# A change to a kernel

A Trainium2 kernel in raw Bass. Each change is traced through the code before it is run; then its result is given, and at the end why.

## The inputs

From the reference program:

~~~python
D_MODEL = 1024
BATCH = 1
SEQ = 512
DEPTH = 1
CHUNK = 64
HEAD_DIM = 64
D_RWKV = 512
D_ATT = 512
D_MIX = D_RWKV + D_ATT
N_RWKV_HEADS = D_RWKV // HEAD_DIM
N_ATT_HEADS = D_ATT // HEAD_DIM
LORA_W = 64
LORA_A = 64
N_LEFT_CHUNKS = 8
BAND = (N_LEFT_CHUNKS + 1) * CHUNK
REL_CLIP = 128
N_REL = CHUNK + REL_CLIP
RMS_EPS = 1e-6
GN_EPS = 64e-5
D_SHIFT = 4 * D_RWKV + LORA_W + LORA_A
D_IN = D_SHIFT + 4 * D_ATT
D_MIX_2 = D_MODEL
SSD_WIDTH = D_MIX_2 // 2
SSD_HEAD_DIM = 64
SSD_HEADS = SSD_WIDTH // SSD_HEAD_DIM
SSD_GROUPS = 2
SSD_STATE = 128
SSD_CONV = 4
SSD_CHUNK = 128
ATTN_WIDTH = D_MIX_2 // 4
ATTN_HEAD_DIM = 64
ATTN_HEADS = ATTN_WIDTH // ATTN_HEAD_DIM
ATTN_BLOCK = 128
CONV_WIDTH = D_MIX_2 - SSD_WIDTH - ATTN_WIDTH
CONV_KERNEL = 31
XBC_WIDTH = SSD_WIDTH + 2 * SSD_GROUPS * SSD_STATE
D_IN_2 = SSD_WIDTH + XBC_WIDTH + SSD_HEADS + 3 * ATTN_WIDTH + ATTN_HEADS + 2 * CONV_WIDTH
N_EXPERT_GROUPS = 4
EXPERTS_PER_GROUP = 8
TOP_K = 2
D_EXPERT = 512
def setup_inputs(seed=0):
    out = dict(first_inputs(seed))
    for name, value in second_inputs(seed + 1).items():
        if name != "x":
            out[name + "_2"] = value
    return out
def setup_inputs(seed=0):
    import zlib
    import numpy as np
    out = dict(_drawn_inputs(seed))
    spreads = {}
    factors = {'b_ada': 3.905,
     'w2': 4.417,
     'k_k': 8.0,
     'k_a': 5.31,
     'lnx_g': 4.336,
     'lnx_b': 8.0,
     'q_norm_g': 8.0,
     'k_norm_g': 8.0,
     'rel_bias': 5.151,
     'norm_mix_g_2': 6.496,
     'ssd_conv_b_2': 7.637,
     'ssd_d_2': 200.0,
     'ssd_norm_g_2': 7.919,
     'fox_f_bias_2': 3.531,
     'fox_norm_g_2': 8.0,
     'cm_conv_b_2': 8.0,
     'cm_ln_g_2': 8.0,
     'cm_ln_b_2': 8.0,
     'norm_ffn_g_2': 5.35,
     'b_router_group_2': 8.0,
     'b_router_expert_2': 8.0,
     'final_norm_g_2': 22.637}
    for name, (base, spread) in spreads.items():
        noise = np.random.default_rng([zlib.crc32(name.encode()), seed]).standard_normal(out[name].shape)
        drawn = base * np.exp(spread * noise) if base else spread * noise
        out[name] = jnp.asarray(drawn.astype(out[name].dtype))
    for name, factor in factors.items():
        out[name] = (out[name] * factor).astype(out[name].dtype)
    return out
~~~

## The kernel

This version passes the check below. Parts that the changes do not touch are left out, as marked.

~~~python
import concourse.bass as bass
from concourse import mybir
from contextlib import ExitStack
P = 128
SEQ, DM = 512, 1024
TT = SEQ // P
KD = DM // P
HD = 64
PAIRS = 4
D_RWKV = 512
N_REL = 192
REL_CLIP, REL_BACK = 128, 63
# ... lines 13 to 19 left out
COLS = [("c", KD), ("c_2", KD), ("norm_g", KD), ("norm_mix_g_2", KD), ("norm_ffn_g_2", KD),
# ... lines 21 to 23 left out
        ("fox_norm_g_2", 2), ("cm_conv_w_2", 2 * CONV_K), ("cm_conv_b_2", 2), ("cm_ln_g_2", 2),
        ("cm_ln_b_2", 2), ("dtf_bias", 1), ("ssd_a_log_2", 1)]
COL_AT, _n = {}, 0
for _name, _w in COLS:
    COL_AT[_name] = _n
    _n += _w
NCOLS = _n
def pack_columns(inputs):
    import numpy as np
    out = np.zeros((P, NCOLS), np.float32)
    for name, w in COLS:
        at = COL_AT[name]
# ... lines 36 to 60 left out
def build_program(nc, A):
    fp32, i32, u32 = mybir.dt.float32, mybir.dt.int32, mybir.dt.uint32
    ALU, ACT, AX = mybir.AluOpType, mybir.ActivationFunctionType, mybir.AxisListType
    MUL, ADD, SUB, MAX, MIN = ALU.mult, ALU.add, ALU.subtract, ALU.max, ALU.min
    V, S, G, T = nc.vector, nc.scalar, nc.gpsimd, nc.tensor
    ctx = ExitStack()
    with ctx:
        def sb(name, shape, dt=fp32):
            return ctx.enter_context(nc.sbuf_tensor(name, shape, dt))
        def sem(name):
            return ctx.enter_context(nc.semaphore(name))
        X = sb("X", [P, TT, DM])
        hT = sb("hT", [P, KD, SEQ])
        yT = sb("yT", [P, KD, SEQ])
        cols = sb("cols", [P, NCOLS])
# ... lines 76 to 84 left out
            def take(self, *shape):
                n = 1
                for d in shape:
                    n *= d
                assert self.at + n <= 36864, (self.at, n)
                a = arena[:, self.at:self.at + n]
                self.at += n
                if len(shape) == 2:
                    a = a.rearrange("p (a b) -> p a b", b=shape[1])
                elif len(shape) == 3:
                    a = a.rearrange("p (a b c) -> p a b c", b=shape[1], c=shape[2])
                return a
        def col(name, k=0):
            return cols[:, COL_AT[name] + k:COL_AT[name] + k + 1]
# ... lines 99 to 115 left out
        def plan(name, by):
            if name in held:
                b = held[name]
                free_banks[0].append(b)
            else:
                b = free_bank()
            bank_of.append(b)
            bank_before.append(last_on[b])
            last_on[b] = len(fills)
            fill_at[name] = len(fills)
            fills.append((name, by))
# ... lines 127 to 239 left out
        for t, half in OUT0:
# ... lines 241 to 284 left out
        plan(("cvar",), "act")
        plan(("st", 2), "dve")
        for i in range(4):
# ... lines 288 to 296 stand in the diff
        plan(("slots",), "dve")
        plan(("places",), "dve")
        given = {"act": {}, "dve": {}}
# ... lines 300 to 307 left out
            def done(self, ins):
                self.n += 1
                ins.then_inc(self.sem, 1)
                self.eng.wait_ge(self.sem, self.n)
        def fill(name, ahead=0):
            n = pe_next[0] + ahead
            assert fills[n][0] == name, (fills[n], name)
            if bank_before[n] is not None:
                old, by = fills[bank_before[n]]
                T.wait_ge(emptied[by], given[by][old])
            return banks[bank_of[n]]
# ... lines 319 to 327 left out
        def take(eng, name):
            eng.wait_ge(filled, fill_at[name] + 1)
            return banks[bank_of[fill_at[name]]]
# ... lines 331 to 389 left out
        s_modst, s_modld = sem("mod_stored"), sem("mod_then_decay_sums_loaded")
# ... lines 391 to 414 left out
        bias = ph2.take(8, 512)
# ... lines 416 to 460 left out
        s_m1free = sem("conv_and_fox_buffers_free")
# ... lines 462 to 473 left out
        xn = yT[:, :, :].rearrange("p k t -> p (k t)").rearrange("p (t d) -> p t d", d=DM)
# ... lines 475 to 477 left out
        CH = lambda c: slice(c * P, (c + 1) * P)
        def sp_block1(sp):
            sp.dma_start(cols[:, :], A["cols"]).then_inc(s_cols, 16)
# ... lines 481 to 511 left out
            sp.wait_ge(s_m1free, 1)
# ... lines 513 to 515 left out
        def pool_block1(eng):
# ... lines 517 to 573 left out
            def mod_cols(i, at):
                eng.dma_start(modc[i], mod_dram[at:at + DM].rearrange("(p k) -> p k", k=KD)).then_inc(s_modld, 16)
# ... lines 576 to 599 left out
            for b in range(step):
                src = bass.AP(er_dram.tensor, 127 - b, [[ERL - step, COPIES], [COPIES * ERL, 8], [1, 512]])
                eng.dma_start(bias[b::step, :, :], src).then_inc(s_biasld, 16)
# ... lines 603 to 605 left out
            done(G.memset(bias[0:64, :, 448:512], -NEG))
            eng.sem_inc(s_const, 1)
        def act_norm(i):
# ... lines 609 to 611 left out
            act.done(S.activation(rstd, ss, ACT.Ln, scale=1.0 / DM, bias=eps_rms))
            act.done(S.activation(rstd, rstd, ACT.Exp, scale=-0.5))
# ... lines 614 to 616 left out
        def act_norm_tile(i, t, junk):
            S.wait_ge(s_blk1, TT * (i - 1) + t + 1)
            act.done(S.activation(junk, X[:, t, :], ACT.Square, accum_out=ss[:, t:t + 1]))
            act.done(S.activation(rstd[:, t:t + 1], ss[:, t:t + 1], ACT.Ln, scale=1.0 / DM, bias=eps_rms))
            act.done(S.activation(rstd[:, t:t + 1], rstd[:, t:t + 1], ACT.Exp, scale=-0.5))
            S.sem_inc(s_sq_rows, 1)
        def act_hT_tile(i, t):
            bank = take(S, ("hT", i, t, 1))
            for j in range(4):
                k = 4 + j
                last = S.activation(hT[:, k, CH(t)], bank[:, CH(j)], ACT.Identity, scale=AB[i][:, k:k + 1],
                                    bias=modc[2 * i][:, k:k + 1])
# ... lines 629 to 644 left out
        def dve_hT_tile(i, t):
            bank = take(V, ("hT", i, t, 0))
            for k in range(4):
                last = V.tensor_scalar(hT[:, k, CH(t)], bank[:, CH(k)], AB[i][:, k:k + 1], modc[2 * i][:, k:k + 1], MUL, ADD)
            empty(V, "dve", last, ("hT", i, t, 0))
        def pe_hT_tile(i, t):
            T.wait_ge(s_xn, NORM0 + TT * (i - 1) + t + 1)
            for half in range(2):
                bank = fill(("hT", i, t, half))
                for j in range(4):
                    last = T.transpose(bank[:, CH(j)], xn_tiles[i - 1][t][:, 4 * half + j::KD], ident[:, :])
                full(last)
        def pe_out_part(i, t, half, bank, ks, first, last):
            for m, k in enumerate(ks):
                ins = T.matmul(bank[:, :], yT[:, k, CH(t)], w_outs[i][:, k, 512 * half:512 * half + 512],
                               start=first and not m, stop=last and m == len(ks) - 1)
            if last:
                full(ins)
# ... lines 663 to 727 left out
        def gram_low(p):
            two = []
# ... lines 730 to 739 left out
        def gram_up(p, j, i, src):
            two = [fill(("gram", p, h, j), h) for h in range(2)]
# ... lines 742 to 756 left out
        def pe_block1(eng):
# ... lines 758 to 934 left out
            def scores(p, t):
# ... lines 936 to 938 left out
                two = [fill(("score", p, t, h), h) for h in range(2)]
# ... lines 940 to 1025 left out
        def act_block1(eng):
# ... lines 1027 to 1042 left out
            for k in range(1, KD, 2):
                bank = take(S, ("hT", 0, k))
                empty(S, "act", S.activation(hT[:, k, :], bank[:, :], ACT.Identity, scale=AB[0][:, k:k + 1],
                                             bias=modc[0][:, k:k + 1]), ("hT", 0, k))
# ... lines 1047 to 1068 left out
            def decay_exp(p):
                eng.wait_ge(s_dec, p + 1)
                S.activation(t_exc, t_exc, ACT.Exp)
                S.activation(fcol[p % 2][:, 0:3], fcol[p % 2][:, 0:3], ACT.Exp)
                S.activation(t_inv, t_cum, ACT.Exp, scale=-1.0)
                act.done(S.activation(t_cum, t_cum, ACT.Exp))
                eng.sem_inc(s_exps, 1)
# ... lines 1076 to 1092 left out
            for p in range(PAIRS):
# ... lines 1094 to 1101 left out
                for i in range(2):
                    for h in range(2):
                        two = b3(take(S, ("gram", p, h, 1 + i))[:, :], 256)
# ... lines 1105 to 1173 left out
            def probs_exp(i, t):
                n = (t + 1) * P
                for h in range(2):
                    u = 2 * (i % 2) + h
                    eng.wait_ge(s_smax, 2 * i + h + 1)
                    act.done(S.activation(sc[:, u, 0:n], sc[:, u, 0:n], ACT.Exp, scale=-1.0, bias=nmx[:, u:u + 1],
# ... lines 1180 to 1191 left out
            act_sigmoid(("agate", 0), (aegs[:, 0, :], None))
            for i, (p, t) in enumerate(STEPS_A):
# ... lines 1194 to 1205 left out
                if t == 3 and p + 1 < PAIRS:
                    act_sigmoid(("agate", p + 1), (aegs[:, (p + 1) % 2, :], None))
# ... lines 1208 to 1214 left out
        def act_sigmoid(name, *tiles):
            sig_at[name] = len(sig_at) + 1
            S.wait_ge(s_sig_in, sig_at[name])
            for e, _ in tiles:
                last = S.activation(e, e, ACT.Ln)
            act.done(last)
            for e, bias in tiles:
                last = S.activation(e, e, ACT.Exp, scale=-1.0, bias=bias) if bias is not None else S.activation(e, e, ACT.Exp, scale=-1.0)
            act.done(last)
            S.sem_inc(s_sig, 1)
        def dve_clamp(name, *tiles):
            sig_clamped[0] += 1
            assert sig_at[name] == sig_clamped[0], name
            for e in tiles:
                last = V.tensor_scalar(e, e, 1.0e18, 1.0, MIN, ADD)
            dve.done(last)
            V.sem_inc(s_sig_in, 1)
        def dve_sigmoid(name):
            V.wait_ge(s_sig, sig_at[name])
# ... lines 1234 to 1247 left out
        def dve_block1(eng):
            eng.wait_ge(s_cols, 16)
            V.tensor_scalar(negw0, cols[:, COL_AT["w0"]:COL_AT["w0"] + 4], -1.0, None, MUL)
            V.tensor_scalar(nega0, cols[:, COL_AT["a0"]:COL_AT["a0"] + 4], -1.0, None, MUL)
            V.tensor_scalar(omka, cols[:, COL_AT["k_a"]:COL_AT["k_a"] + 4], -1.0, 1.0, MUL, ADD)
            V.tensor_scalar(kk1024, cols[:, COL_AT["k_k"]:COL_AT["k_k"] + 4], 1024.0, None, MUL)
            V.tensor_scalar(qneg8, col("q_norm_g"), -HD ** -0.5, None, MUL)
            eng.wait_ge(s_cact_exp, 1)
            silu_into(cact, cact, cols[:, 0:2 * KD])
# ... lines 1257 to 1266 left out
            def shift(name, item, out, mu):
                wait_emptied(eng, name)
                dve.done(V.tensor_tensor(out, raw[:, item % 2, 0:512], raw[:, item % 2, 1:513], SUB))
# ... lines 1270 to 1272 left out
            def proj_shift(p, n):
                j = PROJ_ORDER[n]
                shift(("proj", p, j), 1 + 4 * p + n, gsh[:, p % 2, :] if j == 3 else sh[:, j, :], col("mu_shift", 4 * j + p))
# ... lines 1276 to 1282 left out
            def decays(p):
                dve_sigmoid(("decay", p))
                dve.done(V.tensor_tensor_scan(t_cum, scan_mask, t_ld, 0.0, MUL, SUB))
                cum3 = b3(t_cum)
                dve.done(V.tensor_copy(midf, cum3[:, :, 63]))
                dve.done(V.tensor_tensor(cum3, cum3, midf.rearrange("p (c o) -> p c o", o=1).to_broadcast([P, TT, P]), SUB))
# ... lines 1289 to 1291 left out
            def bonus_in(p):
                dve.done(V.tensor_scalar(t_k2, t_a, col("k_a", p), omka[:, p:p + 1], MUL, ADD))
                dve.done(V.tensor_tensor(t_k2, t_k2, k_, MUL))
                dve.done(V.scalar_tensor_tensor(t_bonus[p % 2], r_, col("r_k", p), t_k2, MUL, MUL))
# ... lines 1296 to 1314 left out
            def pair_out(p):
                dve_sigmoid(("gate", p))
                dve.done(V.tensor_tensor(t_g, t_g, gsh[:, p % 2, :], MUL))
                eng.wait_ge(s_rn, SQUARE["out", p])
                dve.done(V.scalar_tensor_tensor(t_y, t_y, col("lnx_g", p), t_yn, MUL, MUL))
                dve.done(V.scalar_tensor_tensor(t_y, t_y, col("lnx_b", p), t_bonus[p % 2], ADD, ADD))
                dve.done(V.tensor_tensor(yT[:, p, :], t_y, t_g, MUL))
                eng.sem_inc(s_pair, 1)
            shift(("wa",), 0, TW, col("mu_shift", 16))
# ... lines 1324 to 1353 left out
            for p in range(PAIRS):
# ... lines 1355 to 1365 left out
                for i in range(2):
                    for h in range(2):
                        two = b3(take(V, ("gram", p, h, 1 + i))[:, :], 256)
                        m = 4 * h + 2 * i
                        last = V.tensor_copy(LTc[r, m:m + 2, :], two[r, :, r])
# ... lines 1371 to 1423 left out
            def qk_normed(p):
                eng.wait_ge(s_arn, 2 * p + 2)
                V.scalar_tensor_tensor(qns[:, p % 2, :], aq[:, 0, :], qneg8, asq[:, 0, :], MUL, MUL)
                dve.done(V.scalar_tensor_tensor(kns[:, p % 2, :], aq[:, 1, :], col("k_norm_g"), asq[:, 1, :], MUL, MUL))
# ... lines 1428 to 1431 left out
            def gate_made(p):
                dve_sigmoid(("agate", p))
                dve.done(V.tensor_tensor(aegs[:, p % 2, :], aegs[:, p % 2, :], aq[:, 2, :], MUL))
                eng.sem_inc(s_aegate, 1)
            def scores(i, p, t):
                n = (t + 1) * P
                for h in range(2):
# ... lines 1439 to 1441 left out
                    empty(V, "dve", V.tensor_tensor_reduce(
                        out=sc[:, u, 0:n], in0=bank[:, 0:n], in1=bias[:, 2 * p + h, 512 - n:512], scale=1.0,
                        scalar=3.0e38, op0=ADD, op1=MIN, accum_out=nmx[:, u:u + 1]), name)
                    eng.sem_inc(s_smax, 1)
            def probs(i, t):
                n = (t + 1) * P
                both = slice(2 * (i % 2), 2 * (i % 2) + 2)
                eng.wait_ge(s_pexp, 2 * i + 2)
                dve.done(V.reciprocal(rrec[:, both], rsum[:, both]))
# ... lines 1451 to 1454 left out
            def out_rows(p, t):
                name = ("O", p, t)
                bank = take(V, name)
                empty(V, "dve", V.tensor_tensor(yT[:, 4 + p, CH(t)], bank[:, 0:P], aegs[:, p % 2, CH(t)], MUL), name)
# ... lines 1459 to 1461 left out
            for i, (p, t) in enumerate(STEPS_A):
# ... lines 1463 to 1472 left out
                elif not t:
                    eng.wait_ge(s_modld, 16 * 4)
# ... lines 1475 to 1523 left out
        un = m1.take(2, 542)
        cv = m1.take(2, SEQ)
# ... lines 1526 to 1529 left out
        fsc = m1.take(4, SEQ)
        fo = m1.take(2, SEQ)
        acs_high = m1.take(4, SEQ)
        acs_low = yT[:, 0:4, :]
        assert m1.at <= 12352
        m2 = Arena(12352)
        xc = m2.take(8, SEQ)
        xraw = m2.take(2, 516)
        zz = m2.take(4, SEQ)
        e0 = m2.take(4, SEQ)
        cbT = m2.take(2, SEQ)
        xdt = m2.take(TT, 512)
        xde = m2.take(2, 512)
        bmt = m2.take(TT, 2, P)
        prev = m2.take(3, 512)
        dmat = m2.take(2, SEQ)
        l12 = m2.take(SEQ)
        tk = m2.take(TT, 2, 12)
# ... lines 1548 to 1560 stand in the diff
        sgn12, mcol12 = tiny(), tiny()
        fnmx, fsum, frec = tiny(4), tiny(4), tiny(4)
        s_blk1 = sem("block1_done")
        s_sp_in, s_sp_act, s_ac = sem("softplus_ready_for_act"), sem("softplus_act_made"), sem("sums_made")
# ... lines 1565 to 1569 left out
            "fox_squared", "fox_norm_made", "conv_ready_for_act", "conv_act_made"))
        C_CENTERED, C_NORMED = 1, 2
        C_SQUARED, C_NORM, C_EXP = 1, 2, 3
        s_conv = sem("conv_made")
# ... lines 1574 to 1580 stand in the diff
            done = pool.done
            done(G.iota(iota, pattern=[[1, 64]], base=0, channel_multiplier=0, allow_small_or_imprecise_dtypes=True))
            G.memset(half_row[0:MT, :], -4.0)
            done(G.memset(half_row[MT:P, :], -3.0))
# ... lines 1585 to 1599 left out
            done(G.memset(un[:, :, 0:30], 0.0))
            done(G.memset(xraw[:, :, 0:3], 0.0))
# ... lines 1602 to 1608 left out
            spread(acs_low, 0).then_inc(s_modld, 16)
            spread(acs_high, 4).then_inc(s_modld, 16)
            eng.dma_start(wr, A["w_router"].rearrange("(p k) n -> p k n", k=KD)).then_inc(s_gate2, 16)
            eng.dma_start(wrb, bass.AP(A["b_router"].tensor, 0, [[0, P], [1, 36]])).then_inc(s_gate2, 16)
            eng.wait_ge(s_m1free, 1)
            eng.dma_start(gate2, bass.AP(mod_dram.tensor, 5 * DM, [[0, P], [1, DM]])).then_inc(s_gate2, 16)
            for t in range(TT):
                eng.wait_ge(s_xn, NORM0 + TT + t + 1)
                eng.dma_start(xn_dram[CH(t), :], xn_tiles[1][t]).then_inc(s_xnst, 16)
# ... lines 1618 to 1620 left out
        def act_router(eng):
            eng.wait_ge(s_rt_in, 1)
            act.done(S.activation(r_eg, r_eg, ACT.Exp))
            eng.sem_inc(s_rt_exp, 1)
            eng.wait_ge(s_rt_in, 2)
            act.done(S.activation(r_d, r_d, ACT.Exp))
            eng.sem_inc(s_rt_exp, 1)
        def act_block2(eng):
# ... lines 1629 to 1641 left out
            act.done(S.activation(mcol12[0:12], col("ssd_a_log_2")[0:12], ACT.Exp))
            eng.sem_inc(s_sp_act, 1)
            eng.wait_ge(s_const, C_BLOCK2)
            for i in range(2):
                copy_out(("glu_a", i), un[:, i, 30:542])
                if not i:
                    eng.wait_ge(s_sp_in, 1)
                    act.done(S.activation(sp_e, sp_e, ACT.Exp, scale=-1.0))
# ... lines 1650 to 1653 left out
                copy_out(("glu_b", i), cv[:, i, :], func=ACT.Exp, scale=-1.0)
                if not i:
                    act_sigmoid(("glu", 0), (cv[:, 0, :], None))
            for i in range(2):
                copy_out(("fq", i), fq[:, i, :], scale=-HD ** -0.5)
                if not i:
                    act_sigmoid(("glu", 1), (cv[:, 1, :], None))
            for i in range(2):
                copy_out(("fk", i), fk[:, i, :])
            copy_out(("dtf_tok",), tk.rearrange("p c a h -> p (c a h)"), lambda bank: bank[:, 0:96])
            def z_out(i):
                bank = take(S, ("z", i))
                S.activation(zz[:, i, :], bank[:, :], ACT.Copy)
                empty(S, "act", S.activation(e0[:, i, :], bank[:, :], ACT.Exp, scale=-1.0), ("z", i))
                eng.sem_inc(s_zexp, 1)
            def xbc_in(i):
                if i > 1:
                    eng.wait_ge(s_xr, i - 1)
                copy_out(("xbc", i), xraw[:, i % 2, 3:515])
            def xbc_exp(i):
# ... lines 1674 to 1676 left out
                act.done(S.activation(e0[:, i % 2, :], xc[:, i, :], ACT.Exp, scale=-1.0))
                eng.sem_inc(s_xexp, 1)
            def xbc_sigmoid(i):
                act_sigmoid(("xbc", i), (e0[:, i % 2, :], None))
            def probs_exp(i):
                n = (STEPS_F[i][1] + 1) * P
                for h in range(2):
                    u = 2 * (i % 2) + h
                    eng.wait_ge(s_fmx, 2 * i + h + 1)
                    act.done(S.activation(fsc[:, u, 0:n], fsc[:, u, 0:n], ACT.Exp, scale=-1.0, bias=fnmx[:, u:u + 1],
                                          accum_out=fsum[:, u:u + 1]))
                    eng.sem_inc(s_fexp, 1)
            def out_rows(i):
                g, t = STEPS_F[i]
                copy_out(("fO", i), fo[:, g, CH(t)], lambda bank: bank[:, 0:P])
            eng.wait_ge(s_al, 1)
            S.activation(dte.rearrange("p c h -> p (c h)"), dte.rearrange("p c h -> p (c h)"), ACT.Exp)
            act.done(S.activation(al.rearrange("p c h -> p (c h)"), al.rearrange("p c h -> p (c h)"), ACT.Exp))
            eng.sem_inc(s_dte, 1)
            probs_exp(0)
            for i in range(len(STEPS_F)):
# ... lines 1698 to 1701 left out
                for h in range(2):
                    copy_out(("fPT", i, h), fpt[:, 2 * (i % 2) + h, 0:n], lambda bank: bank[:, 0:n])
                if i:
                    out_rows(i - 1)
                    xbc_exp(i - 1)
                if i > 1:
                    xbc_sigmoid(i - 2)
            out_rows(len(STEPS_F) - 1)
            xbc_exp(7)
            xbc_sigmoid(6)
            for i in range(2):
                last = S.activation(fpt[:, i, :], fo[:, i, :], ACT.Square)
            act.done(last)
# ... lines 1715 to 1717 left out
            z_out(0)
            for j in range(2):
                copy_out(("btok", j), bmt[:, 2 * j:2 * j + 2, :, :].rearrange("p c g n -> p (c g n)"))
            copy_out(("fnorm",), fpt[:, 0, :], func=ACT.Ln, scale=1.0 / 256, bias=eps_rms)
# ... lines 1722 to 1731 stand in the diff
                eng.sem_inc(s_ysq, 1)
            def ssd_norm(g):
# ... lines 1734 to 1774 stand in the diff
            ssd_norm(1)
        def pe_block2(eng):
            for i in range(2):
                pe_proj(("glu_a", i))
                if not i:
                    wait_emptied(eng, ("fvd", TT - 1))
                    bank = fill(("dtf",))
                    for t in range(TT):
                        last = T.matmul(bank[0:12, CH(t)], dt_rows[:, t, :], ident[:, :], start=True, stop=True)
# ... lines 1784 to 1790 left out
            for c in range(TT):
                for a, src in ((0, L12), (1, AC12)):
                    last = T.transpose(bank[:, (2 * c + a) * 12:(2 * c + a + 1) * 12], src[:, CH(c)], ident[0:12, 0:12])
            full(last)
            wait_emptied(eng, ("dtf_tok",))
            full(T.matmul(fill(("alast",))[:, 0:48], last_row, tk[:, :, 1, :], start=True, stop=True))
            def scores(i):
                g, t = STEPS_F[i]
                n = (t + 1) * P
                two = [fill(("fs", i, h), h) for h in range(2)]
                for h in range(2):
                    r = slice(64 * h, 64 * h + 64)
                    T.matmul(two[h][:, 0:n], fq[r, g, CH(t)], fk[r, g, 0:n], start=True, stop=False)
                for h in range(2):
                    full(T.matmul(two[h][:, CH(t)], ident16, causal16, start=False, stop=True))
            def turn_probs(i):
                t = STEPS_F[i][1]
                for h in range(2):
                    eng.wait_ge(s_fprob, 2 * i + h + 1)
                    bank = fill(("fPT", i, h))
                    for j in range(t + 1):
                        last = T.transpose(bank[:, CH(j)], fsc[:, 2 * (i % 2) + h, CH(j)], ident[:, :])
                    full(last)
            def out_rows(i):
# ... lines 1815 to 1818 left out
                for j in range(t + 1):
                    for h in range(2):
                        last = T.matmul(bank[64 * h:64 * h + 64, 0:P], fv[:, j, (2 * g + h) * HD:(2 * g + h + 1) * HD],
                                        fpt[:, 2 * (i % 2) + h, CH(j)], start=j == 0, stop=j == t)
# ... lines 1823 to 1833 left out
            for n in range(TT):
                bank = fill(("xtok", n))
                for i in range(4):
                    last = T.transpose(bank[:, CH(i)], xc[:, i, CH(n)], ident[:, :])
# ... lines 1838 to 1840 left out
            for n in range(2):
                bank = fill(("cb", n))
                for c in range(TT):
                    last = T.matmul(bank[:, CH(c)], xc[:, 4 + n, CH(c)], xc[:, 6 + n, CH(c)], start=True, stop=True)
                full(last)
            for n in range(2):
                bank = fill(("btok", n))
                for u in range(2):
                    for g in range(2):
                        last = T.transpose(bank[:, CH(2 * u + g)], xc[:, 4 + g, CH(2 * n + u)], ident[:, :])
                full(last)
            def both(name, src):
                bank = fill(name)
                T.matmul(bank[:, :], ones, src[0], start=True, stop=False)
                full(T.matmul(bank[:, :], ones, src[1], start=False, stop=True))
            eng.wait_ge(s_fsq, 1)
            both(("fnorm",), (fpt[:, 0, :], fpt[:, 1, :]))
            eng.wait_ge(s_conv, 1)
            both(("cmean",), (cv[:, 0, :], cv[:, 1, :]))
# ... lines 1860 to 1866 left out
            def ssd_rows(i):
                eng.wait_ge(s_prev, 1)
                eng.wait_ge(s_gm, 2 * i + 2)
                bank = fill(("ys", i))
                for c in range(TT):
                    for u in range(2):
                        hh = 2 * i + u
                        d, cm = ssd_tiles(hh)
                        o = bank[64 * u:64 * u + 64, CH(c)]
                        last = T.matmul(o, xdt[:, c, hh * HD:(hh + 1) * HD], d[:, CH(c)], start=True, stop=c == 0)
                        if c:
                            last = T.matmul(o, prev[:, c - 1, hh * HD:(hh + 1) * HD], cm[:, CH(c)], start=False, stop=True)
# ... lines 1879 to 1884 left out
            both(("cvar",), (fsc[:, 0, :], fsc[:, 1, :]))
            chunk_state(2)
            for i in range(4):
# ... lines 1888 to 1896 stand in the diff
                for half in range(2):
                    wait_emptied(eng, ("hT", 2, t, half))
                if not t:
                    eng.wait_ge(emptied[by], given[by][old])
                for k in range(KD):
                    last = T.matmul(lg_bank[:, 36 * t:36 * t + 36], hT[:, k, CH(t)], wr[:, k, :], start=k == 0, stop=k == KD - 1)
# ... lines 1903 to 1912 stand in the diff
                for half in range(2):
                    pe_out_part(1, 0, half, two[half], (0, 1), False, False)
                eng.wait_ge(s_y2, 2)
                for half in range(2):
                    pe_out_part(1, 0, half, two[half], (2, 3), False, True)
# ... lines 1918 to 1935 left out
                for n in range(2 * TT):
                    last = T.matmul(bank[MT * q:MT * q + MT, 0:NE + NOV], hot_pos[:, n, :], hot_tile[:, n, :], start=n == 0, stop=n == 2 * TT - 1)
            full(last)
# ... lines 1939 to 1944 stand in the diff
            eng.sem_inc(s_sp_in, 1)
            eng.wait_ge(s_sp_act, SP_ALOG)
            V.tensor_scalar(mcol12[0:12], mcol12[0:12], -1.0, None, MUL)
# ... lines 1948 to 1950 left out
            dve.done(V.scalar_tensor_tensor(sp_e, sp_u, -1.0, sp_e, ADD, SUB))
# ... lines 1952 to 1954 left out
            dve.done(V.tensor_tensor(sp_l, sp_l, sp_e, SUB))
# ... lines 1956 to 1959 left out
            def glu_clamp(i):
                wait_emptied(eng, ("glu_b", i))
                dve_clamp(("glu", i), cv[:, i, :])
            def conv_begin(i):
                dve_sigmoid(("glu", i))
                dve.done(V.tensor_tensor(un[:, i, 30:542], cv[:, i, :], un[:, i, 30:542], MUL))
                dve.done(V.tensor_scalar(cv[:, i, :], un[:, i, 30:542], col("cm_conv_w_2", i * CONV_K + 30),
                                         col("cm_conv_b_2", i), MUL, ADD))
            def conv_taps(i, taps):
                for j in taps:
                    dve.done(V.scalar_tensor_tensor(cv[:, i, :], un[:, i, j:j + SEQ], col("cm_conv_w_2", i * CONV_K + j),
                                                    cv[:, i, :], MUL, ADD))
# ... lines 1972 to 1978 left out
            def x_conv(i):
                wait_emptied(eng, ("xbc", i))
                w = lambda j: col("ssd_conv_w_2", i * SSD_K + j)
                dve.done(V.tensor_scalar(xc[:, i, :], xraw[:, i % 2, 3:515], w(3), col("ssd_conv_b_2", i), MUL, ADD))
                for j in range(3):
                    dve.done(V.scalar_tensor_tensor(xc[:, i, :], xraw[:, i % 2, j:j + SEQ], w(j), xc[:, i, :], MUL, ADD))
                eng.sem_inc(s_xr, 1)
                eng.sem_inc(s_xconv, 1)
# ... lines 1987 to 1992 stand in the diff
            def cb_out(n):
                bank = take(V, ("cb", n))
                empty(V, "dve", V.tensor_tensor(b3(cbT[:, n, :]), b3(bank[:, :]), tri[:, 1:2, :].to_broadcast([P, TT, P]), MUL), ("cb", n))
            def x_out(n):
                bank = take(V, ("xtok", n))
                empty(V, "dve", V.tensor_tensor(b3(xdt[:, n, :], HD), b3(bank[:, :], HD), per_head(tk[:, n, 0, 0:8]), MUL), ("xtok", n))
            def xdt_decayed(c):
                if c >= 2:
# ... lines 2001 to 2017 stand in the diff
                eng.wait_ge(s_zexp, i + 1)
                dve_clamp(("z", i), e0[:, i, :])
            def ssd_gated(i):
                dve_sigmoid(("z", i))
                dve.done(V.tensor_tensor(zz[:, i, :], e0[:, i, :], zz[:, i, :], MUL))
                bank = take(V, ("ys", i))
                empty(V, "dve", V.scalar_tensor_tensor(xc[:, i, :], xc[:, i, :], col("ssd_d_2", i), bank[:, :], MUL, ADD), ("ys", i))
                dve.done(V.tensor_tensor(zz[:, i, :], zz[:, i, :], xc[:, i, :], MUL))
                eng.sem_inc(s_ysq_in, 1)
            def scores(i):
                g, t = STEPS_F[i]
                n = (t + 1) * P
                for h in range(2):
# ... lines 2031 to 2033 left out
                    empty(V, "dve", V.tensor_tensor_reduce(
                        out=fsc[:, u, 0:n], in0=bank[:, 0:n], in1=cumk[:, 2 * g + h, 0:n], scale=1.0,
                        scalar=3.0e38, op0=ADD, op1=MIN, accum_out=fnmx[:, u:u + 1]), name)
                    eng.sem_inc(s_fmx, 1)
            def probs(i):
                n = (STEPS_F[i][1] + 1) * P
                two = slice(2 * (i % 2), 2 * (i % 2) + 2)
                eng.wait_ge(s_fexp, 2 * i + 2)
                dve.done(V.reciprocal(frec[:, two], fsum[:, two]))
                for h in range(2):
                    u = 2 * (i % 2) + h
                    dve.done(V.tensor_scalar(fsc[:, u, 0:n], fsc[:, u, 0:n], frec[:, u:u + 1], None, MUL))
# ... lines 2046 to 2074 left out
            for i in range(2):
                dve.done(V.scalar_tensor_tensor(yT[:, 4 + i, :], fo[:, i, :], col("fox_norm_g_2", i), fpt[:, 0, :], MUL, MUL))
            bank = take(V, ("cmean",))
            V.scalar_tensor_tensor(cv[:, 0, :], bank[:, :], -1.0 / 256, cv[:, 0, :], MUL, ADD)
            empty(V, "dve", V.scalar_tensor_tensor(cv[:, 1, :], bank[:, :], -1.0 / 256, cv[:, 1, :], MUL, ADD), ("cmean",))
            eng.sem_inc(s_cdve, 1)
# ... lines 2081 to 2118 stand in the diff
                    dve.done(V.scalar_tensor_tensor(yT[:, i, :], zz[:, i, :], col("ssd_norm_g_2", i), e0[:, g, :], MUL, MUL))
                eng.sem_inc(s_y2, 1)
            eng.sem_inc(s_slots, 2)
            eng.wait_ge(s_gate2, 48)
# ... lines 2123 to 2126 left out
        def x_clamp(eng, i):
            eng.wait_ge(s_xexp, i + 1)
            dve_clamp(("xbc", i), e0[:, i % 2, :])
        def x_silu(eng, i):
            dve_sigmoid(("xbc", i))
            dve.done(V.tensor_tensor(xc[:, i, :], e0[:, i % 2, :], xc[:, i, :], MUL))
# ... lines 2133 to 2189 left out
        def dve_router(eng):
            done = dve.done
            def first_max(oh, vals, m, n, mi):
# ... lines 2193 to 2196 left out
                done(V.tensor_reduce(mi, c, AX.X, MIN))
# ... lines 2198 to 2202 left out
            done(V.tensor_tensor(r_eg, lg_g, bc(r_m, 4), SUB))
# ... lines 2204 to 2212 left out
            done(V.tensor_tensor(r_d, r_m, r_m1, SUB))
# ... lines 2214 to 2240 left out
            done(V.tensor_tensor(r_xs, r_incl, r_nov, SUB))
# ... lines 2242 to 2247 left out
            done(V.scalar_tensor_tensor(r_xk, r_xk, float(NE - 1), r_ek, ADD, SUB))
# ... lines 2249 to 2282 left out
        yflat = yT[:, :, :].rearrange("p k t -> p (k t)")
# ... lines 2284 to 2338 left out
        def sp_experts(eng):
# ... lines 2340 to 2387 left out
            for t in range(TT):
                eng.wait_ge(s_rows, t + 1)
                eng.dma_start(A["out"][CH(t), :], yg[:, 2 * t, :]).then_inc(s_out, 16)
# ... lines 2391 to 2456 left out
        def pe_experts(eng):
# ... lines 2458 to 2480 left out
            def turn_hidden(tile, steps, n):
                eng.wait_ge(steps.hid, n + 1)
                for j in range(2):
                    last = T.transpose(banks[4][:, CH(j)], tile.hid[:, CH(j)], ident[:, :])
# ... lines 2485 to 2540 left out
            def sums():
# ... lines 2542 to 2569 left out
        def act_experts(eng):
            def gate_exp(tile, steps, ub, n):
                eng.wait_ge(steps.gate_up, n + 2)
                S.activation(tile.hid, banks[1 + ub][:, 0:256], ACT.Exp, scale=-1.0).then_inc(steps.exp, 1)
# ... lines 2574 to 2576 left out
                S.activation(tile.hid, tile.hid, ACT.Exp, scale=-1.0).then_inc(steps.exp, 1)
# ... lines 2578 to 2601 left out
        def dve_experts(eng):
# ... lines 2603 to 2610 left out
            def clamped(tile, steps, n):
                eng.wait_ge(steps.exp, n * 3 + 1)
                V.tensor_scalar(tile.hid, tile.hid, 1.0e18, 1.0, MIN, ADD).then_inc(steps.own, 1)
# ... lines 2614 to 2739 left out
~~~

## The check

Each version is built for the chip and then run in the instruction-level simulator with its race detector on. The run must end, and the outputs must be finite and agree with the reference within bounds. A version can fail by a data race, a semaphore race, a deadlock, NaN or inf, wrong values, a read of memory that it has not written, or a refusal by the build. The simulator fills memory that was never written with NaN and refuses most reads of bytes that still belong to an earlier tile.

## Change 1, to the kernel above

~~~diff
--- before.py
+++ after.py
@@ -288,9 +288,8 @@
             if i < 2:
                 plan(("z", i + 2), "act")
             plan(("ys", i), "dve")
-            if i == 2:
-                plan(("snorm", 0), "act")
-        plan(("snorm", 1), "act")
+        for g in range(2):
+            plan(("snorm", g), "act")
         plan_out(1)
         plan(("logits",), "dve")
         plan(("rank",), "dve")
@@ -1548,13 +1547,15 @@
         al = m2.take(TT, 12)
         dte = m2.take(TT, 12)
         fpt = m2.take(4, SEQ)
+        ntk = m2.take(TT, 8)
+        neg_ln_b = m2.take(2)
         gate2, out_tmp = arena[:, 8192:8192 + DM], arena[:, 9216:9216 + 512]
         assert m2.at <= RING_AT, m2.at
         bsq = bmt.rearrange("p c g n -> p (c g n)").rearrange("p (i t) -> p i t", i=2)
         def ssd_tiles(h):
             u = h % 2
             sums = acs_low[:, h, :] if h < 4 else acs_high[:, h - 4, :]
-            return (dmat[:, u, :] if h // 2 % 2 == 0 else xraw[:, u, 0:SEQ]), sums
+            return (dmat[:, u, :] if h < 2 else xraw[:, u, 0:SEQ] if h < 4 else fpt[:, h - 4, :]), sums
         sp_x, sp_e, sp_u, sp_l = (e0[0:12, 0, :], e0[0:12, 1, :], dmat[0:12, 0, :], dmat[0:12, 1, :])
         L12 = l12[0:12, :]
         AC12 = cactB[0:12, :, :].rearrange("p k m -> p (k m)")
@@ -1574,7 +1575,7 @@
         s_zexp = sem("z_exp_made")
         s_al, s_dte, s_xde = sem("chunk_sums_made"), sem("end_decays_made"), sem("xdt_decayed")
         s_prev = sem("states_made")
-        s_dd, s_dexp, s_gm = sem("decay_logs_made"), sem("decay_matrix_made"), sem("ssd_operands_made")
+        s_dexp, s_gm = sem("decay_matrix_made"), sem("ssd_operands_made")
         s_ysq_in, s_ysq, s_srn = sem("ssd_gated"), sem("ssd_squared"), sem("ssd_norm_made")
         s_gate2 = sem("gate2_loaded")
         def pool_block2(eng):
@@ -1722,10 +1723,11 @@
             act.done(S.activation(fpt[:, 0, :], fpt[:, 0, :], ACT.Exp, scale=-0.5))
             eng.sem_inc(s_frn, 1)
             def decay_exp(h):
-                eng.wait_ge(s_dd, h + 1)
-                d, c = ssd_tiles(h)
-                S.activation(d, d, ACT.Exp)
-                act.done(S.activation(c, c, ACT.Exp))
+                d, sums = ssd_tiles(h)
+                for c in range(TT):
+                    last = S.activation(d[:, CH(c)], sums[:, CH(c)], ACT.Exp, bias=ntk[:, c, h:h + 1])
+                act.done(last)
+                act.done(S.activation(sums, sums, ACT.Exp))
                 eng.sem_inc(s_dexp, 1)
             def y_square(i, out):
                 act.done(S.activation(out, zz[:, i, :], ACT.Square))
@@ -1734,41 +1736,42 @@
                 copy_out(("snorm", g), e0[:, g, :], func=ACT.Ln, scale=1.0 / 256, bias=eps_rms)
                 act.done(S.activation(e0[:, g, :], e0[:, g, :], ACT.Exp, scale=-0.5))
                 eng.sem_inc(s_srn, 1)
+            eng.wait_ge(s_modld, 16 * 6)
+            decay_exp(0)
+            decay_exp(1)
             eng.wait_ge(s_cdve, C_CENTERED)
             for i in range(2):
                 last = S.activation(fsc[:, i, :], cv[:, i, :], ACT.Square)
             act.done(last)
             eng.sem_inc(s_cact2, 1)
-            decay_exp(0)
-            decay_exp(1)
+            decay_exp(2)
+            decay_exp(3)
             eng.wait_ge(s_xc, 8)
             z_out(1)
             copy_out(("cvar",), fsc[:, 0, :], func=ACT.Ln, scale=1.0 / 256, bias=eps_rms)
             act.done(S.activation(fsc[:, 0, :], fsc[:, 0, :], ACT.Exp, scale=-0.5))
             eng.sem_inc(s_cact2, 1)
+            decay_exp(4)
+            decay_exp(5)
             eng.wait_ge(s_cdve, C_NORMED)
             for i in range(2):
-                last = S.activation(un[:, i, 0:SEQ], cv[:, i, :], ACT.Exp, scale=-1.0)
+                last = S.activation(un[:, i, 0:SEQ], cv[:, i, :], ACT.Exp, scale=-1.0, bias=neg_ln_b[:, i:i + 1])
             act.done(last)
             eng.sem_inc(s_cact2, 1)
-            decay_exp(2)
-            decay_exp(3)
             act_sigmoid(("cnv",), (un[:, 0, 0:SEQ], None), (un[:, 1, 0:SEQ], None))
             act_sigmoid(("z", 0), (e0[:, 0, :], None))
             z_out(2)
-            for i in range(4):
-                if 0 < i < 3:
-                    decay_exp(2 * i + 2)
-                    decay_exp(2 * i + 3)
-                if i == 1:
-                    z_out(3)
-                if i < 2:
-                    eng.wait_ge(s_ysq_in, i + 1)
-                    y_square(i, bsq[:, i, :])
-                if i < 3:
-                    act_sigmoid(("z", i + 1), (e0[:, i + 1, :], None))
-                if i == 2:
-                    ssd_norm(0)
+            decay_exp(6)
+            decay_exp(7)
+            eng.wait_ge(s_ysq_in, 1)
+            y_square(0, bsq[:, 0, :])
+            act_sigmoid(("z", 1), (e0[:, 1, :], None))
+            z_out(3)
+            act_sigmoid(("z", 2), (e0[:, 2, :], None))
+            act_sigmoid(("z", 3), (e0[:, 3, :], None))
+            eng.wait_ge(s_ysq_in, 2)
+            y_square(1, bsq[:, 1, :])
+            ssd_norm(0)
             eng.wait_ge(s_ysq_in, 4)
             for i in (2, 3):
                 y_square(i, xdt[:, i, :])
@@ -1888,9 +1891,6 @@
                 if i < 2:
                     pe_proj(("z", i + 2))
                 ssd_rows(i)
-                if i == 2:
-                    eng.wait_ge(s_ysq, 2)
-                    both(("snorm", 0), (bsq[:, 0, :], bsq[:, 1, :]))
             lg_bank = banks[bank_of[fill_at[("logits",)]]]
             old, by = fills[bank_before[fill_at[("logits",)]]]
             def logits(t):
@@ -1903,10 +1903,12 @@
                 if t == TT - 1:
                     full(last)
             def first_tile():
-                two = [fill(("out", 1, 0, half), 1 + half) for half in range(2)]
+                two = [fill(("out", 1, 0, half), 2 + half) for half in range(2)]
                 eng.wait_ge(s_m1free, 1)
-                for half in range(2):
-                    pe_out_part(1, 0, half, two[half], (4, 5, 6, 7), True, False)
+                pe_out_part(1, 0, 0, two[0], (4, 5, 6, 7), True, False)
+                eng.wait_ge(s_ysq, 2)
+                both(("snorm", 0), (bsq[:, 0, :], bsq[:, 1, :]))
+                pe_out_part(1, 0, 1, two[1], (4, 5, 6, 7), True, False)
                 eng.wait_ge(s_ysq, 4)
                 both(("snorm", 1), (xdt[:, 2, :], xdt[:, 3, :]))
                 eng.wait_ge(s_y2, 1)
@@ -1939,6 +1941,7 @@
         s_y2, s_chosen, s_hot = sem("y2_made"), sem("experts_chosen"), sem("slots_hot")
         def dve_block2(eng):
             eng.wait_ge(s_const, C_BLOCK2)
+            dve.done(V.tensor_scalar(neg_ln_b, cols[:, COL_AT["cm_ln_b_2"]:COL_AT["cm_ln_b_2"] + 2], -1.0, None, MUL))
             bank = take(V, ("dtf",))
             empty(V, "dve", V.tensor_scalar(sp_x, bank[0:12, :], col("dtf_bias")[0:12], sgn12[0:12], ADD, MUL), ("dtf",))
             dve.done(V.scalar_tensor_tensor(sp_e, sp_x, -1.0, sp_x, MUL, MAX))
@@ -1987,6 +1990,7 @@
             fl = lambda a: a.rearrange("p c h -> p (c h)")
             bank = take(V, ("alast",))
             V.tensor_copy(fl(al), bank[:, 0:48])
+            V.tensor_scalar(ntk, tk[:, :, 1, 0:8], -1.0, None, MUL)
             empty(V, "dve", V.tensor_tensor(dte, b3(bank[:, 0:48], 12), tk[:, :, 1, :], SUB), ("alast",))
             eng.sem_inc(s_al, 1)
             per_head = lambda a: a.rearrange("p (h o) -> p h o", o=1).to_broadcast([P, 8, HD])
@@ -2001,17 +2005,11 @@
                     eng.wait_ge(filled, fill_at[("st", c - 2)] + 1)
                 dve.done(V.tensor_tensor(b3(xde[:, c % 2, :], HD), b3(xdt[:, c, :], HD), per_head(dte[:, c, 0:8]), MUL))
                 eng.sem_inc(s_xde, 1)
-            def decay_logs(h):
-                d, sums = ssd_tiles(h)
-                for c in range(TT):
-                    last = V.tensor_scalar(d[:, CH(c)], sums[:, CH(c)], tk[:, c, 1, h:h + 1], 0.0, SUB, MIN)
-                dve.done(last)
-                eng.sem_inc(s_dd, 1)
             def ssd_operands(h):
                 d, cm = ssd_tiles(h)
                 g = h // 4
                 eng.wait_ge(s_dexp, h + 1)
-                V.tensor_tensor(d, d, cbT[:, g, :], MUL)
+                V.scalar_tensor_tensor(d, d, 1.0, cbT[:, g, :], MIN, MUL)
                 dve.done(V.tensor_tensor(cm, cm, xc[:, 6 + g, :], MUL))
                 eng.sem_inc(s_gm, 1)
             def z_clamp(i):
@@ -2081,38 +2079,33 @@
             state(0)
             xdt_decayed(2)
             state(1)
-            eng.wait_ge(s_modld, 16 * 6)
-            decay_logs(0)
-            decay_logs(1)
+            ssd_operands(0)
+            ssd_operands(1)
             eng.wait_ge(s_cact2, C_NORM)
             for i in range(2):
-                dve.done(V.scalar_tensor_tensor(cv[:, i, :], cv[:, i, :], col("cm_ln_g_2", i), fsc[:, 0, :], MUL, MUL))
-                dve.done(V.tensor_scalar(cv[:, i, :], cv[:, i, :], col("cm_ln_b_2", i), None, ADD))
+                last = V.scalar_tensor_tensor(cv[:, i, :], cv[:, i, :], col("cm_ln_g_2", i), fsc[:, 0, :], MUL, MUL)
+            dve.done(last)
             eng.sem_inc(s_cdve, 1)
             state(2)
             eng.sem_inc(s_prev, 1)
-            ssd_operands(0)
-            ssd_operands(1)
-            decay_logs(2)
-            decay_logs(3)
             eng.wait_ge(s_cact2, C_EXP)
             dve_clamp(("cnv",), un[:, 0, 0:SEQ], un[:, 1, 0:SEQ])
-            dve_sigmoid(("cnv",))
-            for i in range(2):
-                dve.done(V.tensor_tensor(yT[:, 6 + i, :], un[:, i, 0:SEQ], cv[:, i, :], MUL))
-            eng.sem_inc(s_m1free, 1)
             z_clamp(0)
             ssd_operands(2)
             ssd_operands(3)
-            for i in range(4):
-                if 0 < i < 3:
-                    decay_logs(2 * i + 2)
-                    decay_logs(2 * i + 3)
-                    ssd_operands(2 * i + 2)
-                    ssd_operands(2 * i + 3)
+            dve_sigmoid(("cnv",))
+            for i in range(2):
+                last = V.scalar_tensor_tensor(yT[:, 6 + i, :], cv[:, i, :], col("cm_ln_b_2", i), un[:, i, 0:SEQ], ADD, MUL)
+            dve.done(last)
+            eng.sem_inc(s_m1free, 1)
+            ssd_gated(0)
+            for i in (1, 2):
+                z_clamp(i)
+                ssd_operands(2 * i + 2)
+                ssd_operands(2 * i + 3)
+            z_clamp(3)
+            for i in range(1, 4):
                 ssd_gated(i)
-                if i < 3:
-                    z_clamp(i + 1)
             for g in range(2):
                 eng.wait_ge(s_srn, g + 1)
                 for i in (2 * g, 2 * g + 1):
~~~

### Trace

1. The diff, hunk by hunk.
- Plan: `("snorm", 0)` moves from after `ys 2` to after `ys 3`.
- Arena m2: `ntk` [P,4,8] and `neg_ln_b` [P,2] follow `fpt`. `ssd_tiles` puts heads 0-1 in `dmat`, 2-3 in `xraw`, 4-7 in `fpt[:, 0..3]`.
- `s_dd` is dropped.
- ACT: `decay_exp` reads `sums` with bias `ntk`. It now holds the wait `s_modld >= 96`. The conv exp takes bias `neg_ln_b`. Decays, z and squares are reordered.
- PE: the `snorm 0` matmuls move into `first_tile`, with `ahead` 2 and 3.
- DVE: writes `neg_ln_b` and `ntk`, loses `decay_logs`, clamps in `ssd_operands` with `MIN` 1.0, folds `cm_ln_b_2` into the last product, and is reordered.

2. PSUM order. The plan tail is `cvar, st 2, z 2, ys 0, z 3, ys 1, ys 2, ys 3, snorm 0, snorm 1`, then the out tiles. On entry to `first_tile`, `pe_next` stands at `snorm 0`, so the two out tiles are 2 and 3 ahead, matching `2 + half`. The first `both` fills at offset 0. `pe_out_part(..., False)` calls no `full`, so the second `both` again meets offset 0 at `snorm 1`. The asserts on `fills[n][0]` hold. Each open accumulation group has its own planned bank, so the `start` of `snorm 0` clears bits only in its own bank.

3. Can the out fills wait on something behind them? `free_bank` is not printed. The previous tenants could be z or ys banks. They are emptied by `z_out` or `ssd_gated`, and `ssd_gated(3)` needs z sigmoids that ACT issues before `ssd_norm(0)`. None of these depends on `snorm 0`.

4. Space. m2 starts at 12352. Sizes: xc 4096, xraw 1032, zz 2048, e0 2048, cbT 1024, xdt 2048, xde 1024, bmt 1024, prev 1536, dmat 1024, l12 512, tk 96, al 48, dte 48, fpt 2048, sum 19656. With 32 + 2 more, the end is 32042 elements (128168 bytes), against 32008 before. `RING_AT` is not printed, so the assert cannot be evaluated; growth is 136 bytes. Below 36864 it is clear.

5. Who writes the new tiles? `neg_ln_b` is written right after `eng.wait_ge(s_const, C_BLOCK2)`, the same gate behind which DVE first writes `e0` and `dmat`. The pool's wait before that signal is left out. `dve.done` completes it, and ACT reads it after `C_NORMED`. `ntk` is written between the `al` copy and the `empty(...)` instruction, whose completion DVE awaits before `s_al`. It stands exactly where `al` stands, and ACT waited `s_al` before the first `decay_exp`. VectorE completes in queue order here, and the reader is ordered by a semaphore. `tk` was complete, because the `alast` matmul waits `("dtf_tok",)` emptied and DVE waits for that fill.

6. `s_modld`: the removed DVE wait of 96 covered the two `spread` loads. ACT now has it before `decay_exp(0)`, and DVE's later access to `sums` follows `s_dexp`. Does Pool's spread need ACT beyond that point? Its waits are left out. The sums it spreads already exist, since `dtf_tok` transposes `AC12` and ACT has passed that bank, so the printed lines show no cycle.

7. Tile reuse.
- `dmat`: softplus scratch, finished before `s_al`; ACT writes it later.
- `xraw`: last read by `x_conv(7)`. ACT's `xbc_exp(7)` is behind that conv, and `decay_exp(2)` is further behind `C_CENTERED`.
- `fpt[:, 0]`: DVE reads it for `yT[:, 4 + i, :]`, each with `dve.done`, before it increments `s_cdve`. ACT waits `C_CENTERED` before `decay_exp(4)`.
- `fpt[:, 1]`: read by the `fnorm` matmul, which ACT took.
- `fpt[:, 2..3]`: read by the `fO` matmuls, whose banks ACT emptied.

The old d-tile reuse between heads 0 and 4 disappears.

8. Could `sums` be overwritten too early? `decay_exp` runs four activations from `sums` into `d`, then `act.done(last)`, then exponentiates in place. For h=0, 3 and 7 that is `acs_low[0]`, `acs_low[3]` and `acs_high[3]`. `acs_high` was used past `s_m1free` before too, and `gate2` with `out_tmp` ends at 9728. With m1 ending at 12352 at most, whether `acs_high` lies above 9728 depends on lines left out, but that layout is unchanged.

9. Deadlock walk. ACT: decays 0-1, `C_CENTERED`, squares, decays 2-3, z 1, cvar, decays 4-5, `C_NORMED`, conv exp, sigmoids cnv and z 0, z 2, decays 6-7, `s_ysq_in >= 1`. DVE: operands 0-1, `C_NORM`, normed, state 2, `C_EXP`, clamps cnv and z 0, operands 2-3, cnv product, gated 0. That gives `s_ysq_in` = 1, with `s_gm` = 2 admitting `ys 0`. Then DVE clamps z 1, does operands 4-5, clamps z 2 (`s_zexp` 3), and does operands 6-7. `z_clamp(3)` needs `z_out(3)`, which ACT issues after sigmoid z 1, whose clamp is already given. PE places z 3 after `ys 0`, available. Gated 1-3 follow. ACT's `s_ysq_in >= 2` is met, then `snorm 0` needs `s_ysq` = 2, then 4. The clamp order cnv, z 0..3 equals the sigmoid order, so the assert holds.

10. Overwrites at the tail. `bsq` lies over `bmt`. `s_ysq_in` = 1 implies `ys 0` filled, hence `chunk_state(2)` finished. `ssd_norm(0)` writes `e0[:, 0]` after gated 0 read it; `ssd_norm(1)` writes `e0[:, 1]` after `s_ysq_in` 4. Closed.

11. Conv arithmetic: exp(-cv - b) is exp(-(cv + b)), and `(cv ADD b) MUL un` restores the product. The two normed writes are independent, and the last one's completion covers both. `(cv ADD b)` reads SBUF operands and one [P,1] scalar, legal on VectorE.

12. Decay arithmetic. Before: exp(min(s_t - s_s, 0)). Now: min(exp(s_t - s_s), 1), equal mathematically. Above the diagonal the exponent is positive and can pass 88 over 128 steps, so exp may become +inf. `V.scalar_tensor_tensor(d, d, 1.0, cbT[:, g, :], MIN, MUL)` takes min(inf, 1) = 1 before multiplying by the masked zero, so no inf*0 arises. The Trainium skill gives +Inf as this engine's defined result of exp for an input of +Inf. The check asks for finite outputs; whether a transient inf in scratch is rejected is not printed. The input draws for `ssd_a_log_2` are also not printed. This is the largest remaining doubt.

13. Weighing. No ordering fault, cycle or illegal operand appears in the printed lines. The riskiest new access is ACT's unclamped exp into `fpt[:, 0..3]` and its siblings. Memory order is closed by `eng.wait_ge(s_cdve, C_CENTERED)`, and the value by `MIN` ahead of `MUL`. A strict check on transient infinities would give E. The forecast is that the version passes.

Verdict before the run: it passes the check (chance of passing: 71 in 100).

### Result

The version produced NaN or inf.

~~~text
NonfiniteError: dt.float32@yT_set:[[4096, 128], [1, 128]]_acted has 7136 nonfinite elements, 43.5546875%
~~~

## Trying a fix

Step 12 found it. The `yT` operand is head 0's `acs_low`; its 7136 nonfinite results fit within the 8128 entries above one 128-square's diagonal. `MIN` comes too late, so the exponent must be capped before `ACT.Exp`: Relu on ScalarE does this without restoring `decay_logs`.

~~~diff
--- before.py
+++ after.py
@@ -1548,5 +1548,4 @@
         dte = m2.take(TT, 12)
         fpt = m2.take(4, SEQ)
-        ntk = m2.take(TT, 8)
         neg_ln_b = m2.take(2)
         gate2, out_tmp = arena[:, 8192:8192 + DM], arena[:, 9216:9216 + 512]
@@ -1726,6 +1725,7 @@
                 d, sums = ssd_tiles(h)
                 for c in range(TT):
-                    last = S.activation(d[:, CH(c)], sums[:, CH(c)], ACT.Exp, bias=ntk[:, c, h:h + 1])
+                    last = S.activation(d[:, CH(c)], sums[:, CH(c)], ACT.Relu, scale=-1.0, bias=tk[:, c, 1, h:h + 1])
                 act.done(last)
+                S.activation(d, d, ACT.Exp, scale=-1.0)
                 act.done(S.activation(sums, sums, ACT.Exp))
                 eng.sem_inc(s_dexp, 1)
@@ -1991,5 +1991,4 @@
             bank = take(V, ("alast",))
             V.tensor_copy(fl(al), bank[:, 0:48])
-            V.tensor_scalar(ntk, tk[:, :, 1, 0:8], -1.0, None, MUL)
             empty(V, "dve", V.tensor_tensor(dte, b3(bank[:, 0:48], 12), tk[:, :, 1, :], SUB), ("alast",))
             eng.sem_inc(s_al, 1)
~~~

Relu of `tk - sums` is the negated clamped exponent, so the following Exp with scale -1.0 stays at most 1. `act.done(last)` separates the two passes over `d`, and the second completion covers both exponentials. The arena shrinks by 32 elements, and `tk` was already complete for ACT. The extra activation per head adds no cross-engine wait. What remains is build support for `ACT.Relu` and any ordering or race fault that the early stop hid. Chance of passing: 80 in 100.

The patched version passed the check.

The run confirms that capping the exponent before `ACT.Exp` cures the fault; the patched version was not run on a chip. The build took `ACT.Relu`, and no second fault showed. "head 0's" is only likely, since the message names no head. "above one 128-square's diagonal" is below it with partitions as rows. The patch gives up `ntk` and the single pass into `d`; `MIN` with 1.0 is now needless. Dropping `ntk` was not tested alone.

## Why change 1 failed

The deciding rule comes from the check's "NaN or inf" and the message (`_acted`): an infinity in the result of an activation is refused, even where a later instruction would discard it. Before the change, `0.0, SUB, MIN` in `decay_logs` bounded the exponent before any exp. On a chip (not run) the code's order, min with 1 and then times the masked zero, would likely give the right value.

The trace in hindsight. Step 12 reached the exact line and arithmetic, then left it open: "whether a transient inf in scratch is rejected is not printed". The printed check lists "NaN or inf" among the failures without limiting it to the outputs, so the doubt deserved more weight. Its "Above the diagonal" holds only if the free axis is taken as the rows; with partitions as rows the positive exponents lie below it. Step 13 then counted `MIN` ahead of `MUL` as closing the value, although it closes only what follows the activation.

Step 5 says VectorE "completes in queue order" to cover the unwaited `ntk` write. The Trainium skill's VectorE page warns that the DRAIN is not a data-visibility fence, so that order alone would not cover an unwaited reader on VectorE itself; here the reader is ACT, behind `s_al`. The message reports nothing about it, and the patched version has no `ntk`.

To carry over. When a change moves a clamp from before an exp to after it, evaluate the exp on the entries that a mask discards later. If the check inspects intermediates, an overflow there fails even when the final product is right.
